# A change to a kernel

A Trainium2 kernel in Tile for eight cores. Each change is traced through the code before it is run; then its result is given, and at the end why.

## The inputs

From the reference program:

~~~python
D_MODEL = 1024
BATCH = 1
SEQ = 512
DEPTH = 2
DEC_BATCH = 1
DEC_SEQ = 512
PAST_LEN = 128
N_META = 16
GRID_W = 64
Q_BLOCK = 128
RMS_EPS = 1e-6
ROPE_THETA = 10000.0
MLA_HEADS = 4
MLA_Q_RANK = 384
MLA_KV_RANK = 256
MLA_NOPE = 128
MLA_ROPE = 64
MLA_V = 128
MLA_QK = MLA_NOPE + MLA_ROPE
CONV_DIM = D_MODEL // 2
CONV_WIDTH = 3
IN0_SPLITS = (MLA_Q_RANK, MLA_KV_RANK, MLA_ROPE, CONV_DIM, CONV_DIM, CONV_DIM)
IN0_DIM = MLA_Q_RANK + MLA_KV_RANK + MLA_ROPE + 3 * CONV_DIM
MIX0_DIM = MLA_HEADS * MLA_V + CONV_DIM
GQA_Q_HEADS = 8
GQA_KV_HEADS = 2
GQA_GROUP = GQA_Q_HEADS // GQA_KV_HEADS
GQA_HEAD_DIM = 128
AXIAL_DIM = GQA_HEAD_DIM // 2
IN1_DIM = (GQA_Q_HEADS + 2 * GQA_KV_HEADS) * GQA_HEAD_DIM
MIX1_DIM = GQA_Q_HEADS * GQA_HEAD_DIM
FFN_HIDDEN = ((8 * D_MODEL + 3 * 256 - 1) // (3 * 256)) * 256
N_EVEN = (DEPTH + 1) // 2
N_ODD = DEPTH // 2
kernel_name = 'hybrid_mla_conv_gqa_axial_encoder'
_drawn_inputs = setup_float32
def setup_float32(seed: int = 0) -> dict:
    key = jax.random.key(0)
    ks = jax.random.split(key, 22)
    def dense(k, shape, fan_in):
        return jax.random.normal(k, shape, jnp.float32) * fan_in ** -0.5
    def gain(k, shape):
        return 1.0 + 0.02 * jax.random.normal(k, shape, jnp.float32)
    return {
        'x_prompt': jax.random.normal(ks[0], (BATCH, SEQ, D_MODEL), jnp.float32),
        'x_sample': jax.random.normal(ks[1], (DEC_BATCH, DEC_SEQ, D_MODEL), jnp.float32),
        'meta_tokens': jax.random.normal(ks[2], (N_META, D_MODEL), jnp.float32),
        'mix_norm_g': gain(ks[3], (DEPTH, D_MODEL)),
        'ffn_norm_g': gain(ks[4], (DEPTH, D_MODEL)),
        'mla_w_in': dense(ks[5], (N_EVEN, D_MODEL, IN0_DIM), D_MODEL),
        'mla_q_a_g': gain(ks[6], (N_EVEN, MLA_Q_RANK)),
        'mla_kv_a_g': gain(ks[7], (N_EVEN, MLA_KV_RANK)),
        'mla_w_uq': dense(ks[8], (N_EVEN, MLA_Q_RANK, MLA_HEADS * MLA_QK), MLA_Q_RANK),
        'mla_w_ukv': dense(ks[9], (N_EVEN, MLA_KV_RANK, MLA_HEADS * (MLA_NOPE + MLA_V)), MLA_KV_RANK),
        'mla_q_g': gain(ks[10], (N_EVEN, MLA_QK)),
        'mla_k_g': gain(ks[11], (N_EVEN, MLA_QK)),
        'conv_w': dense(ks[12], (N_EVEN, CONV_WIDTH, CONV_DIM), CONV_WIDTH),
        'even_w_out': dense(ks[13], (N_EVEN, MIX0_DIM, D_MODEL), MIX0_DIM),
        'gqa_w_qkv': dense(ks[14], (N_ODD, D_MODEL, IN1_DIM), D_MODEL),
        'gqa_q_g': gain(ks[15], (N_ODD, GQA_HEAD_DIM)),
        'gqa_k_g': gain(ks[16], (N_ODD, GQA_HEAD_DIM)),
        'odd_w_out': dense(ks[17], (N_ODD, MIX1_DIM, D_MODEL), MIX1_DIM),
        'ffn_w1': dense(ks[18], (DEPTH, D_MODEL, FFN_HIDDEN), D_MODEL),
        'ffn_w3': dense(ks[19], (DEPTH, D_MODEL, FFN_HIDDEN), D_MODEL),
        'ffn_w2': dense(ks[20], (DEPTH, FFN_HIDDEN, D_MODEL), FFN_HIDDEN),
    }
def setup_float32(seed=0):
    import zlib
    import numpy as np
    out = dict(_drawn_inputs(seed))
    spreads = {}
    factors = {'ffn_norm_g': 3.177,
     'mla_q_a_g': 8.0,
     'mla_kv_a_g': 8.0,
     'mla_q_g': 8.0,
     'mla_k_g': 8.0,
     'gqa_q_g': 24.251,
     'gqa_k_g': 23.796}
    for name, (base, spread) in spreads.items():
        noise = np.random.default_rng([zlib.crc32(name.encode()), seed]).standard_normal(out[name].shape)
        drawn = base * np.exp(spread * noise) if base else spread * noise
        out[name] = jnp.asarray(drawn.astype(out[name].dtype))
    for name, factor in factors.items():
        out[name] = (out[name] * factor).astype(out[name].dtype)
    return out
def setup_inputs():
    return {k: jnp.asarray(v).astype(jnp.bfloat16) for k, v in setup_float32(0).items()}
~~~

## The kernel

This version passes the check below. Parts that the changes do not touch are left out, as marked.

~~~python
import numpy as np
import ml_dtypes
from concourse import mybir, bass
from concourse.libnrt import PhysicalAddress, get_dma_mask_from_physical, logical_to_physical_core_id
BF = mybir.dt.bfloat16
F16 = mybir.dt.float16
F32 = mybir.dt.float32
ACT = mybir.ActivationFunctionType
ALU = mybir.AluOpType
AX = mybir.AxisListType
POOL = mybir.EngineType.Pool
EPS = 1e-6
SQ = 0.25
NW = 9
GROUP = [list(range(8))]
ALL = ("core_a", "core_b", "hbm")
def input_shard_spec():
    return {
        "x_prompt": (None, ALL, None),
        "x_sample": (None, ALL, None),
        "meta_tokens": (ALL, None),
        "ffn_w1": (None, None, "hbm"),
        "ffn_w3": (None, None, "hbm"),
        "ffn_w2": (None, "hbm", None),
    }
def _tables():
    def freqs(dim):
        return (np.float32(10000.0) ** (-np.arange(0, dim, 2, dtype=np.float32) / np.float32(dim))).astype(np.float32)
# ... lines 29 to 44 left out
def _consts():
    ident = np.eye(128, dtype=np.float32)
    perm = np.zeros((128, 128), np.float32)
    for i in range(128):
        perm[(i // 64) * 64 + (i % 64 + 32) % 64, i] = 1.0
    return np.concatenate([ident, perm], axis=1)
def pair_send(tc, cc, out_ap, in_ap, sem):
    n = 0
    for arm in tc.SwitchCoreId([POOL], n=128):
        ph = logical_to_physical_core_id(arm.logical ^ 1, 0, trn_type="TRN2")
        pa = PhysicalAddress.from_phys(ph)
        mask = get_dma_mask_from_physical(arm.pa.phys, ph)
        n = bin(mask).count("1")
        cc.remote_dma(out_ap, in_ap, remote_sem=sem, pid=pa.pnc, routing_id=pa.rid, dma_engine_mask=mask)
    return n
def root_send(tc, cc, out, in_ap, sem):
    n = 0
    for arm in tc.SwitchCoreId([POOL], n=128):
        r = arm.logical % 8
        ph = logical_to_physical_core_id(arm.logical - r, 0, trn_type="TRN2")
        pa = PhysicalAddress.from_phys(ph)
        mask = get_dma_mask_from_physical(arm.pa.phys, ph)
        if arm.logical < 8:
            n += bin(mask).count("1")
        cc.remote_dma(out[:, r, :], in_ap, remote_sem=sem, pid=pa.pnc, routing_id=pa.rid, dma_engine_mask=mask)
    return n
def kernel(tc, ins, outs):
    nc = tc.nc
    with (
        tc.sbuf_pool(name="one", bufs=1) as one,
        tc.sbuf_pool(name="wp", bufs=1) as wp,
        tc.sbuf_pool(name="tmp", bufs=2) as tmp,
        tc.psum_pool(name="ps", bufs=1) as ps,
    ):
        Kernel(tc, nc, ins, outs, one, wp, tmp, ps).run()
class Kernel:
    def __init__(self, tc, nc, ins, outs, one, wp, tmp, ps):
        self.tc, self.nc, self.ins, self.outs = tc, nc, ins, outs
        self.one, self.wp, self.tmp, self.ps = one, wp, tmp, ps
        self.wdma = []
        self.depth, self.hold = 3, None
        self.flip = 0
    def T(self, name, shape, dt, tag=None, bufs=1):
        return self.one.tile(shape, dt, name=name, tag=tag or name, bufs=bufs)
    def B(self, shape, dt, name):
        return self.tmp.tile(shape, dt, name=name, tag="big", bufs=8)
    def S2(self, dt=F32):
        return self.ps.tile([128, 2, 512 if dt == F32 else 1024], dt, name="pS", tag="S", bufs=2)
    def M(self, dt=F32):
        return self.ps.tile([128, 512 if dt == F32 else 1024], dt, name="pM", tag="M", bufs=4)
    def paced(self, ins):
        self.wdma.append(ins)
        if self.hold is not None:
            self.tc.add_manual_dep(
# ... lines 99 to 104 left out
        if len(self.wdma) > self.depth:
            self.tc.add_manual_dep(
# ... lines 107 to 109 left out
    def wload(self, name, src, k, width, tag="wc", parts=4):
        bufs = NW if tag == "wc" else 1
        t = self.wp.tile([128, k, width], BF, name=name, tag=tag, bufs=bufs)
        step = (k + parts - 1) // parts
        for a in range(0, k, step):
            b = min(k, a + step)
            self.paced(self.nc.sync.dma_start(out=t[:, a:b, :], in_=src[:, a:b, :]))
        return t
    def wcols(self, name, w2d, c0, c1, **kw):
        v = w2d.rearrange("(k p) n -> p k n", p=128)
        return self.wload(name, v[:, :, c0:c1], w2d.shape[0] // 128, c1 - c0, **kw)
    def load_ffn13(self, l, parts=(0, 1, 2)):
        w1, w3 = self.ins["ffn_w1"][l], self.ins["ffn_w3"][l]
        if parts[0] == 0:
            self.w1, self.w3 = [], []
        for i in parts:
            a, b = ((0, 512), (512, 1024), (1024, 1408))[i]
            self.w1.append(self.wcols(f"w1_{l}_{i}", w1, a, b))
            self.w3.append(self.wcols(f"w3_{l}_{i}", w3, a, b))
    def load_ffn2(self, l):
        v = self.ins["ffn_w2"][l].rearrange("(k p) n -> p k n", p=128)
        self.w2 = [self.wload(f"w2_{l}_{i}", v[:, a:b, :], b - a, 1024) for i, (a, b) in enumerate([(0, 4), (4, 8), (8, 11)])]
    def rstd(self, out, ss, n, eps=EPS, mul=1.0):
        self.nc.scalar.activation(out, ss, ACT.Ln, bias=eps / mul ** 2, scale=1.0 / n / mul ** 2)
        self.nc.scalar.activation(out, out, ACT.Exp, scale=-0.5)
    def mm(self, out, lhsT, rhs, start, stop):
        return self.nc.tensor.matmul(out, lhsT, rhs, start=bool(start), stop=bool(stop))
    def warm(self, n):
        p = self.M()
        for _ in range(n):
            self.mm(p[:], self.ones[:], self.fill[:], True, True)
    def run(self):
        nc, tc, ins = self.nc, self.tc, self.ins
        T, B, S2, M, mm = self.T, self.B, self.S2, self.M, self.mm
        V, A, G = nc.vector, nc.scalar, nc.gpsimd
        x01 = T("x01", [66, 2, 1024], BF, "hres", 2)
        xs = [x01[:, s, :] for s in range(2)]
        ident_b = T("identb", [128, 128], BF)
        c16 = T("c16", [128, 256], F16)
        cb = nc.inline_tensor(np.eye(128, dtype=np.float32).astype(ml_dtypes.bfloat16), name="cident")
        cf = nc.inline_tensor(_consts().astype(np.float16), name="cperm")
        ct = nc.inline_tensor(_tables(), name="ctab")
        rows0, rowsA, rowsB = T("rows0", [16, 128], BF), T("rowsA", [9, 128], BF), T("rowsB", [30, 128], BF)
        nc.sync.dma_start(out=xs[0][0:64, :], in_=ins["x_prompt"][0])
        nc.scalar.dma_start(out=ident_b[:], in_=cb[:, :])
# ... lines 155 to 164 left out
        wconv = [self.wcols(f"wconv{i}", win, 704 + 512 * i, 1216 + 512 * i) for i in (1, 2, 0)]
        self.depth = 3
        wout0 = [self.wcols(f"wo0_{i}", ins["even_w_out"][0], 512 * i, 512 * i + 512) for i in range(2)]
        self.load_ffn13(0)
        self.load_ffn2(0)
        nc.gpsimd.dma_start(out=rowsA[0:3, :], in_=ins["mla_q_a_g"].rearrange("o (k p) -> (o k) p", p=128))
        nc.gpsimd.dma_start(out=rowsA[3:5, :], in_=ins["mla_kv_a_g"].rearrange("o (k p) -> (o k) p", p=128))
        for i, nm in enumerate(["mla_q_g", "mla_k_g"]):
            nc.gpsimd.dma_start(out=rowsA[5 + 2 * i:6 + 2 * i, :], in_=ins[nm][:, 0:128])
            nc.gpsimd.dma_start(out=rowsA[6 + 2 * i:7 + 2 * i, :].rearrange("o (j c) -> o j c", j=2),
                                in_=ins[nm][:, 128:192].unsqueeze(1).to_broadcast([1, 2, 64]))
        nc.gpsimd.dma_start(out=c16[:], in_=cf[:, :])
        pid_g = nc.gpsimd.partition_id()
        tab = T("tab", [128, 4, 66], F32)
        nc.gpsimd.dma_start(out=tab[:].rearrange("p a b -> p (a b)"), in_=ct[bass.ds(pid_g, 1), :, :].rearrange("o p f -> (o p) f"))
        nc.gpsimd.dma_start(out=rowsB[0:16, :], in_=ins["ffn_norm_g"].rearrange("l (k p) -> (l k) p", p=128))
        nc.gpsimd.dma_start(out=rowsB[16:28, :], in_=ins["conv_w"].rearrange("o j (k p) -> (o j k) p", p=128))
        nc.gpsimd.dma_start(out=rowsB[28:29, :], in_=ins["gqa_q_g"][:, :])
        nc.gpsimd.dma_start(out=rowsB[29:30, :], in_=ins["gqa_k_g"][:, :])
        ones = self.ones = T("ones", [128, 128], BF)
        self.fill = T("fill", [128, 512], BF)
        V.memset(ones[:], 1.0)
        V.memset(self.fill[:], 0.0)
        omask = T("omask", [128, 2, 128], BF)
        V.memset(omask[:], 0.0)
        for i in range(2):
            V.memset(omask[64 * i:64 * i + 64, i, :], 1.0)
        eone = T("eone", [128, 128], BF)
        V.memset(eone[:], 1.5)
        self.ident = c16[:, 0:128]
        perm = c16[:, 128:256]
        self.pbuf = [T(f"pbuf{i}", [128, 640], F16) for i in range(3)]
        self.vk = T("vk", [128, 5, 128], F16)
        for t in self.pbuf:
            G.memset(t[:, 528:640], 0.0)
        G.memset(self.vk[:, 4, :], 0.0)
        sndA = T("sndA", [128, 3, 8, 66], F16, "snd1")
        sndB = T("sndB", [64, 2, 8, 66], F16, "snd2")
        rcvA = T("rcvA", [128, 3, 8, 66], F16)
        rcvB = T("rcvB", [128, 2, 8, 66], F16)
        G.memset(rcvB[64:128], 0.0)
        esnd = T("esnd", [128, 32], F32)
        ercv = T("ercv", [128, 8, 32], F32)
        orcv0 = T("orcv0", [128, 8, 66], F16)
        kvrcv = T("kvrcv", [128, 2, 8, 66], F16)
        qrcv = [T(f"qrcv{i}", [128, 8, 64], F16) for i in range(2)]
        orcv1 = [T(f"orcv1_{i}", [128, 8, 64], F16) for i in range(2)]
        hrcv = [T("hrcv0", [128, 8, 132], F16), T("hrcv1", [128, 8, 128], F16)]
        rrcv = [T("rrcv0", [128, 132], F32), T("rrcv1", [128, 128], F32)]
        prcv0 = [T(f"prcv0_{i}", [128, 4, 132], F16) for i in range(2)]
        cuts = [(0, 512), (512, 768), (768, 1024)]
        prcv1 = [T(f"prcv1_{i}", [128, b - a], F16) for i, (a, b) in enumerate(cuts)]
        frcv = [T(f"frcv{i}", [128, 8, b - a], BF) for i, (a, b) in enumerate(cuts)]
        shared = [rcvA, rcvB, ercv, orcv0, kvrcv, *qrcv, *orcv1, *hrcv, *rrcv, *prcv0, *prcv1, *frcv]
        def bc(ap, n):
            return ap.unsqueeze(1).to_broadcast([ap.shape[0], n, ap.shape[-1]])
        def cols(ap, n):
            return ap.rearrange("p (a c) -> p a c", c=n)
        hT = T("hT", [128, 8, 132], F32, "hres", 2)
        hTs = hT[:].rearrange("p k (s c) -> p k s c", s=2)
        with tc.collective(replica_groups=GROUP, shared_outs=[t[:] for t in shared], sems=24) as cc:
            sem = iter(cc.sems)
            def a2a(dst, src, pat):
                s = next(sem)
                i = cc.remote_dma_broadcast_einops(dst, src, remote_sem=s, rearrange=pat)
                return lambda: cc.wait_inc(s, i, acquire=[dst])
            wp = M()
            xp = [M(BF)[:].rearrange("p (k c) -> p k c", k=8) for s in range(2)]
            gp0 = M(BF)
            with tc.manual_schedule(engines={mybir.EngineType.PE}):
                for i, n in enumerate((6, 0, 5)):
                    for _ in range(n):
                        mm(wp[:], ones[:], self.fill[:], True, True)
                    if i < 2:
                        for k in range(8):
                            nc.tensor.transpose(xp[i][:, k, 0:66], xs[i][:, 128 * k:128 * k + 128], ident_b[0:66, 0:66])
                    if i == 0:
                        nc.tensor.transpose(gp0[:, 0:16], rows0[:], ident_b[0:16, 0:16])
            gt0 = T("gt0", [128, 16], F32)
            V.tensor_copy(gt0[:], gp0[:, 0:16])
            hi0 = T("hi0", [128, 8, 132], F16, "hn", 3)
            lo0 = T("lo0", [128, 8, 132], F16, "hn", 3)
            sq0 = B([128, 8, 132], BF, "sq0")
            hi0s, lo0s, sq0s = (t[:].rearrange("p k (s c) -> p k s c", s=2) for t in (hi0, lo0, sq0))
            g0b = gt0[:, 0:8].unsqueeze(2).to_broadcast([128, 8, 66])
            with tc.manual_schedule(engines={mybir.EngineType.DVE, mybir.EngineType.Activation}):
                for s in range(2):
                    for h in (slice(0, 4), slice(4, 8)):
                        V.tensor_tensor(hi0s[:, h, s, :], xp[s][:, h, 0:66], g0b[:, h, :], op=ALU.mult)
                    A.copy(hTs[:, :, s, :], xp[s][:, :, 0:66])
                for h in range(2):
                    A.activation(sq0[:, 4 * h:4 * h + 4, :], hT[:, 4 * h:4 * h + 4, :], ACT.Square)
                f0 = [B([128, 4, 132], F32, f"f0{h}") for h in range(2)]
                for h in range(2):
                    k = slice(4 * h, 4 * h + 4)
                    for c in ((slice(0, 66), slice(66, 132)) if h == 0 else (slice(0, 132),)):
                        V.tensor_tensor(f0[h][:, :, c], hT[:, k, c], gt0[:, k].unsqueeze(2).to_broadcast([128, 4, c.stop - c.start]), op=ALU.mult)
                        V.tensor_tensor(lo0[:, k, c], f0[h][:, :, c], hi0[:, k, c], op=ALU.subtract)
            def latent(dst, w, i, m, hx, j, last=2):
                for k in range(8):
                    mm(dst, w[:, k, 128 * i:128 * i + m], hx[:, k, :], i == 0 and j == 0 and k == 0, i == last and j == 1 and k == 7)
            lk, lq = M(), M()
            gA, gB = T("gA", [128, 9], F32), T("gB", [128, 30], F32)
            r0 = T("r0", [128, 132], F32)
            r02 = B([128, 132], F32, "r02")
            cqs = B([128, 3, 132], F32, "cqs")
            sqc = B([128, 3, 132], BF, "sqc")
            cks = B([128, 2, 132], F32, "cks")
            sqk = B([128, 2, 132], BF, "sqk")
            krt = B([64, 132], F32, "krt")
            wq_h = wuq[:].rearrange("p k (h e) -> p k h e", h=4)
            wkv_h = wukv[:].rearrange("p k (h e) -> p k h e", h=4)
            wqr = T("wqr", [128, 3, 4, 64], BF)
            G.tensor_copy(wqr[:], wq_h[:, :, :, 128:192])
            wqr2 = wqr[:].rearrange("p k h e -> p k (h e)")
            cu = T("cu", [128, 4, 2, 70], F16)
            gb = T("gb", [128, 4, 132], F32)
            gcs = T("gcs", [128, 4, 132], F32, "al1")
            krs = T("krs", [128, 132], F16)
            krg = T("krg", [128, 132], F16)
            for t in (krs, krg):
                G.memset(t[64:128, :], 0.0)
            krow = T("krow", [128, 128], F16)
            G.memset(krow[:], 1.0)
            G.memset(krow[64:65, :], 2.0 ** -10)
            G.memset(cu[:], 0.0)
            pair = lambda t: t[:].rearrange("p (b t) c -> p b (t c)", b=2)
            flat = lambda t, i: t[:, i].rearrange("p r c -> p (r c)")
            nb = lambda ap: ap.rearrange("p (a c) -> p a c", a=2)
            def split(src, nt, g0, name):
                gb = gA[:, g0:g0 + nt].unsqueeze(2).to_broadcast([128, nt, 132])
                hi, lo = T(f"lhi{name}", [128, nt, 132], F16), T(f"llo{name}", [128, nt, 132], F16)
                fg = B([128, nt, 132], F32, "fg")
                V.tensor_tensor(hi[:], src, gb, op=ALU.mult)
                V.tensor_tensor(fg[:], src, gb, op=ALU.mult)
                V.tensor_tensor(lo[:], fg[:], hi[:], op=ALU.subtract)
                return hi, lo
            def up(dst, w, parts, nk):
                n = 0
                for part in parts:
                    for k in range(nk):
                        mm(dst, w(k), part[:, k, :], n == 0, n == len(parts) * nk - 1)
                        n += 1
            def conv(part, z, t):
                for k in range(8):
                    mm(z[:, 132 * (t % 2):132 * (t % 2) + 132], wconv[part][:, k, 128 * t:128 * t + 128], hi0[:, k, :], k == 0, k == 7)
            E = mybir.EngineType
            with tc.manual_schedule(engines={E.PE, E.DVE, E.Activation}):
                for k in range(8):
                    for i in range(3):
                        mm(lq[:, 132 * i:132 * i + 132], wlq[:, k, 128 * i:128 * i + 128], hi0[:, k, :], i == 0 and k == 0, False)
                ssx = M()
                for k in range(8):
                    if k == 4:
                        for kk in range(8):
                            mm(ssx[:, 0:132], ones[:], sq0[:, kk, :], kk == 0, kk == 7)
                        self.rstd(r0[:], ssx[:, 0:132], 1024)
                    for i in range(3):
                        mm(lq[:, 132 * i:132 * i + 132], wlq[:, k, 128 * i:128 * i + 128], lo0[:, k, :], False, i == 2 and k == 7)
                gpA = M(BF)
                nc.tensor.transpose(gpA[:, 0:9], rowsA[:], ident_b[0:9, 0:9])
                A.copy(gA[:], gpA[:, 0:9])
                V.tensor_tensor(cqs[:], cols(lq[:, 0:396], 132), bc(r0[:], 3), op=ALU.mult)
                A.activation(sqc[:], cqs[:], ACT.Square)
                qh = T("lhiq", [128, 3, 132], F16)
                V.tensor_tensor(qh[:], cqs[:], gA[:, 0:3].unsqueeze(2).to_broadcast([128, 3, 132]), op=ALU.mult)
                for j, hx in enumerate((hi0, lo0)):
                    for i in (0, 2, 1):
                        m = 128 if i < 2 else 64
                        latent(lk[0:m, 132 * i:132 * i + 132], wlk, i, m, hx, j, 1)
                V.tensor_tensor(cks[:], cols(lk[:, 0:264], 132), bc(r0[:], 2), op=ALU.mult)
                A.activation(sqk[:], cks[:], ACT.Square)
                V.tensor_tensor(krt[:], lk[0:64, 264:396], r0[0:64, :], op=ALU.mult)
                khl = split(cks[:], 2, 3, "k")
                for t in range(3):
                    mm(ssx[:, 132:264], ones[:], sqc[:, t, :], t == 0, t == 2)
                eq = T("eq", [128, 132], BF)
                qrs, qrg = T("qrs", [128, 264], F16), T("qrg", [128, 264], F16)
                rk, sv, wk = (B([128, 132], F32, nm) for nm in ("rk", "sv", "wk"))
                rotk = T("rotk", [64, 132], F32)
                rot = T("rotq", [128, 264], F32, "al3")
                t2, t2k = B([128, 264], F32, "t2"), B([64, 132], F32, "t2k")
                sqn, sqkn = B([128, 2, 264], F16, "sqn"), B([128, 2, 264], F16, "sqkn")
                rq, rkn = B([128, 2, 264], F32, "rq"), B([128, 2, 264], F32, "rkn")
                gpB = M(BF)
                qn, kn = [M()], [M()]
                qn.append(M())
                kn.append(M())
                qp = S2()
                def nope(raw, w, parts, nk, pr):
                    for h in (2 * pr, 2 * pr + 1):
                        up(raw[pr][:, 132 * (h % 2):132 * (h % 2) + 132], lambda k: w[:, k, h, 0:128], parts, nk)
                for pr in range(2):
                    up(qp[:, 0, 132 * pr:132 * pr + 132], lambda k: wqr2[:, k, 128 * pr:128 * pr + 128], (qh,), 3)
                nope(qn, wq_h, (qh,), 3, 0)
                for t in range(2):
                    mm(ssx[:, 264:396], ones[:], sqk[:, t, :], t == 0, t == 1)
                nope(qn, wq_h, (qh,), 3, 1)
                nc.tensor.transpose(gpB[:, 0:30], rowsB[:], ident_b[0:30, 0:30])
                A.activation(qrg[:], qp[:, 0, 0:264], ACT.Copy, scale=gA[:, 6:7])
                A.activation(rk[:], ssx[:, 264:396], ACT.Ln, bias=EPS, scale=1.0 / 256)
                A.activation(wk[:], ssx[:, 264:396], ACT.Copy, bias=EPS * SQ * SQ, scale=SQ * SQ / 256)
                A.activation(eq[:], ssx[:, 132:264], ACT.Copy, scale=EPS / 384 * SQ * SQ, bias=0.0)
                A.activation(krs[64:65, :], ssx[64:65, 264:396], ACT.Copy, scale=192 * EPS / 256 * SQ * SQ * 2.0 ** 10, bias=0.0)
                A.activation(qrs[:], qp[:, 0, 0:264], ACT.Square, scale=SQ)
                A.activation(sqn[:, 0], qn[0][:, 0:264], ACT.Square, scale=SQ)
                A.copy(gB[:], gpB[:, 0:30])
                A.activation(sqn[:, 1], qn[1][:, 0:264], ACT.Square, scale=SQ)
                A.activation(sv[:], rk[:], ACT.Exp, scale=0.5)
                A.activation(rk[:], rk[:], ACT.Exp, scale=-0.5)
                G.tensor_scalar(krg[0:64, :], krt[:], gA[0:64, 8:9], None, op0=ALU.mult)
                kr2 = B([64, 132], F32, "kr2")
                G.tensor_tensor(kr2[:], krt[:], krt[:], op=ALU.mult)
                G.tensor_tensor(krs[0:64, :], kr2[:], wk[0:64, :], op=ALU.mult)
                mm(qp[:, 1, 264:396], perm, krg[:], True, False)
                mm(qp[:, 1, 0:264], perm, qrg[:], False, True)
                V.tensor_tensor(cols(t2k[:], 66), cols(qp[0:64, 1, 264:396], 66), bc(tab[0:64, 1, :], 2), op=ALU.mult)
                V.tensor_tensor(cols(t2[:], 66), cols(qp[:, 1, 0:264], 66), bc(tab[:, 1, :], 4), op=ALU.mult)
                G.tensor_tensor(cols(rotk[:], 66), cols(krg[0:64, :], 66), bc(tab[0:64, 0, :], 2), op=ALU.mult)
                G.tensor_tensor(cols(rot[:], 66), cols(qrg[:], 66), bc(tab[:, 0, :], 4), op=ALU.mult)
                G.tensor_tensor(rotk[:], rotk[:], t2k[:], op=ALU.add)
                G.tensor_tensor(rotk[:], rotk[:], sv[0:64, :], op=ALU.mult)
                V.tensor_tensor(rot[:], rot[:], t2[:], op=ALU.add)
                G.tensor_tensor(r02[:], r0[:], r0[:], op=ALU.mult)
                nope(kn, wkv_h, khl, 2, 0)
                nope(kn, wkv_h, khl, 2, 1)
                for pr in range(2):
                    A.activation(sqkn[:, pr], kn[pr][:, 0:264], ACT.Square, scale=SQ)
                ssq = S2()
                for pr in range(2):
                    for hh in range(2):
                        c = slice(132 * hh, 132 * hh + 132)
                        mm(ssq[:, pr, c], ones[:], sqn[:, pr, c], True, False)
                        mm(ssq[:, pr, c], omask[:, hh, :], qrs[:, 132 * pr:132 * pr + 132], False, False)
                        mm(ssq[:, pr, c], eone[:], eq[:], False, True)
                A.activation(rq[:], ssq[:, :, 0:264], ACT.Ln, bias=EPS * EPS * 192, scale=1.0 / (SQ * SQ))
                ssk = S2()
                for pr in range(2):
                    for hh in range(2):
                        c = slice(132 * hh, 132 * hh + 132)
                        mm(ssk[:, pr, c], ones[:], sqkn[:, pr, c], True, False)
                        mm(ssk[:, pr, c], krow[:], krs[:], False, True)
                A.activation(rkn[:], ssk[:, :, 0:264], ACT.Ln, bias=EPS * EPS, scale=1.0 / (192 * SQ * SQ))
                A.activation(rq[:], rq[:], ACT.Exp, scale=-0.5)
                A.activation(rkn[:], rkn[:], ACT.Exp, scale=-0.5)
                vn = S2()
                for h in range(4):
                    up(vn[:, h // 2, 132 * (h % 2):132 * (h % 2) + 132], lambda k: wkv_h[:, k, h, 128:256], khl[:1], 2)
                for pr in range(2):
                    c = slice(264 * pr, 264 * pr + 264)
                    V.scalar_tensor_tensor(flat(sndA, 0)[:, c], qn[pr][:, 0:264], gA[:, 5:6], rq[:, pr, :], op0=ALU.mult, op1=ALU.mult)
                sBq = sndB[:, 0].rearrange("p (pr hh s) c -> p pr hh (s c)", pr=2, hh=2)
                for hh in range(2):
                    q = slice(64 * hh, 64 * hh + 64)
                    (G, V)[hh].tensor_tensor(sBq[:, :, hh, :], nb(rot[q, :]), rq[q, :, 132 * hh:132 * hh + 132], op=ALU.mult)
                for pr in range(2):
                    c = slice(264 * pr, 264 * pr + 264)
                    V.scalar_tensor_tensor(flat(sndA, 1)[:, c], kn[pr][:, 0:264], gA[:, 7:8], rkn[:, pr, :], op0=ALU.mult, op1=ALU.mult)
                    G.tensor_tensor(cols(flat(sndB, 1)[:, c], 132), bc(rotk[:], 2), cols(rkn[0:64, pr, :], 132), op=ALU.mult)
                V.tensor_tensor(flat(sndA, 2).rearrange("p (b h c) -> p b h c", b=2, h=2), vn[:, :, 0:264].rearrange("p b (h c) -> p b h c", h=2),
                                rk[:].unsqueeze(1).unsqueeze(1).to_broadcast([128, 2, 2, 132]), op=ALU.mult)
                gw = T("gw", [128, 12], F32)
                V.tensor_copy(gw[:], gB[:, 16:28])
                wB = a2a(rcvB[0:64], sndB[:], "R p f S c -> S p f R c")
                wA = a2a(rcvA[:, 0:2], sndA[:, 0:2], "R p f S c -> S p f R c")
                wV = a2a(rcvA[:, 2], sndA[:, 2], "R p S c -> S p R c")
                z0 = S2()
                for t in range(4):
                    conv(0, z0[:, t // 2], t)
                V.tensor_tensor(gcs[:].rearrange("p (b t) c -> p b t c", b=2), z0[:, :, 0:264].rearrange("p b (t c) -> p b t c", t=2),
                                r02[:].unsqueeze(1).unsqueeze(1).to_broadcast([128, 2, 2, 132]), op=ALU.mult)
                z1 = [M(), M()]
                for b in range(2):
                    for t in (2 * b, 2 * b + 1):
                        conv(1, z1[b], t)
                    c4 = cu[:, 2 * b:2 * b + 2]
                    z4 = z1[b][:, 0:264].rearrange("p (t s c) -> p t s c", t=2, s=2)
                    g4 = gcs[:, 2 * b:2 * b + 2, :].rearrange("p t (s c) -> p t s c", s=2)
                    V.tensor_tensor(c4[:, :, :, 1:65], z4[:, :, :, 0:64], g4[:, :, :, 0:64], op=ALU.mult)
                    V.tensor_tensor(c4[:, :, :, 67:69], z4[:, :, :, 64:66], g4[:, :, :, 64:66], op=ALU.mult)
            dg01 = T("dg01", [128, 2, 4, 128], BF, "al0")
            dg = [dg01[:, 0], dg01[:, 1], T("dg2", [128, 4, 128], BF)]
            for j in range(3):
                G.tensor_tensor(dg[j][:], bc(self.ident, 4), gw[:, 4 * j:4 * j + 4].unsqueeze(2).to_broadcast([128, 4, 128]), op=ALU.mult)
            z2 = []
            def conv2(half):
                z2.append(M())
                for t in (2 * half, 2 * half + 1):
                    conv(2, z2[half], t)
            def gate(b):
                V.tensor_tensor(gb[:, 2 * b:2 * b + 2, :], cols(z2[b][:, 0:264], 132), bc(r0[:], 2), op=ALU.mult)
            conv2(0)
            gate(0)
            ev = esnd[:].rearrange("p (t s e) -> p t s e", t=4, s=2)
            for e, pos in enumerate((1, 64, 67, 68)):
                G.tensor_copy(ev[:, :, :, e], cu[:, :, :, pos])
            s3 = next(sem)
            i3 = cc.remote_dma_broadcast_einops(ercv[:], esnd[:], remote_sem=s3, repeat="R p f -> S p R f")
            wA()
            wB()
            wV()
            yc = T("yc", [128, 4, 132], F16)
            def conv_tail():
                cc.wait_inc(s3, i3, acquire=[ercv[:]])
                evp = T("evp", [128, 10, 4, 2, 4], F32, "al2")
                G.memset(evp[:], 0.0)
                G.tensor_copy(evp[:, 1:9].rearrange("p r t s e -> p r (t s e)"), ercv[:])
                G.tensor_copy(evp[:, 0, :, :, 1], evp[:, 8, :, :, 3])
                G.tensor_copy(evp[:, 9, :, :, 2], evp[:, 1, :, :, 0])
                for (off, src), pos in zip(((0, 1), (2, 0), (0, 3), (2, 2)), (0, 65, 66, 69)):
                    G.tensor_copy(cu[:, :, :, pos], evp[:, bass.ds(pid_g + off, 1), :, :, src].rearrange("p o t s -> p (o t) s"))
            conv_tail()
            yp = []
            def conv_pe(b):
                if b == 0:
                    yp.append(S2())
                for i in range(2):
                    t = 2 * b + i
                    for j in range(3):
                        mm(yp[0][:, b, 136 * i:136 * i + 136], dg[j][:, t, :], cu[:, t, :, j:j + 68], j == 0, j == 2)
            def conv_out(b):
                y4 = yc[:].rearrange("p t (s c) -> p t s c", s=2)
                g4 = gb[:].rearrange("p t (s c) -> p t s c", s=2)
                y = yp[0][:, b, 0:272].rearrange("p (t s c) -> p t s c", t=2, s=2)
                t = slice(2 * b, 2 * b + 2)
                V.tensor_tensor(y4[:, t, :, 0:64], y[:, :, :, 0:64], g4[:, t, :, 0:64], op=ALU.mult)
                V.tensor_tensor(y4[:, t, :, 64:66], y[:, :, :, 66:68], g4[:, t, :, 64:66], op=ALU.mult)
            osnd0 = T("osnd0", [128, 528], F16, "osnd")
            fl = lambda t, i: t[:, i].rearrange("p r c -> p (r c)")
            wo = []
            def out0(last):
                if last:
                    wo.append(a2a(orcv0[:], osnd0[:].rearrange("p (s c) -> p s c", s=8), "R p S c -> S p R c"))
            self.attention("a0", [([fl(rcvA, 0)], fl(rcvA, 1)), ([fl(rcvB, 0)], fl(rcvB, 1))], fl(rcvA, 2), 528, osnd0, 5, lambda g: out0(True),
                           {"fill": lambda: conv2(1), 0: lambda: gate(1), "c3": lambda: conv_pe(0), "c4": lambda: conv_pe(1),
                            4: lambda: conv_out(0), "end": lambda: conv_out(1)})
            h1 = T("h1", [128, 8, 132], F32, "hres", 2)
            hg = T("hg0", [128, 8, 132], F16, "hn", 3)
            sqh = B([128, 8, 132], BF, "sqh")
            pj = [M(), M(), M()]
            where = lambda o: pj[o // 3][:, 132 * (o % 3):132 * (o % 3) + 132]
            with tc.manual_schedule(engines={mybir.EngineType.DVE}):
                for k in range(4, 8):
                    for o in range(8):
                        mm(where(o), wout0[o // 4][:, k, 128 * (o % 4):128 * (o % 4) + 128], yc[:, k - 4, :], k == 4 and o % 3 == 0, False)
                wo[0]()
                for o0, o1 in ((0, 3), (3, 6), (6, 8)):
                    for o in range(o0, o1):
                        for h in range(4):
                            mm(where(o), wout0[o // 4][:, h, 128 * (o % 4):128 * (o % 4) + 128], fl2(orcv0, h), False, h == 3 and o == o1 - 1)
                    pv = cols(pj[o0 // 3][:, 0:132 * (o1 - o0)], 132)
                    self.land(h1, hT[:, o0:o1, :], pv, hg, sqh, gB[:, 0:8], o0, o1, 132)
            w2 = self.w2
            g = self.ffn_hidden(cc, sem, hg, self.fold(sqh, ((0, 3), (3, 6), (6, 8)), 132), hrcv[0], rrcv[0], 132)
            psnd = [T(f"psnd0_{i}", [128, 4, 132], F16, f"al{i + 2}") for i in range(2)]
            waits = []
            for half in range(2):
                for b in range(2):
                    p = M()
                    self.ffn_tiles(p, b, half, g["P"], w2)
                    A.copy(psnd[half][:, 2 * b:2 * b + 2, :], cols(p[:, 0:264], 132))
                s5 = next(sem)
                i5 = pair_send(tc, cc, prcv0[half][:], psnd[half][:], s5)
                waits.append((s5, i5, prcv0[half]))
            wqkv = [self.wcols(f"wqkv{i}", ins["gqa_w_qkv"][0], 512 * i, 512 * i + 512) for i in (2, 0, 1)]
            wout1 = [self.wcols(f"wo1_{i}", ins["odd_w_out"][0], 512 * i, 512 * i + 512) for i in range(2)]
            self.w1, self.w3 = [self.wcols("w1_1_0", ins["ffn_w1"][1], 0, 512)], []
            h1b = T("h1b", [128, 8, 132], F32, "hres", 2)
            hq = T("hg1", [128, 8, 132], F16, "hn", 3)
            sqb = B([128, 8, 132], BF, "sqb")
            for half in range(2):
                s5, i5, pr = waits[half]
                cc.wait_inc(s5, i5, acquire=[pr[:]])
                sl = slice(4 * half, 4 * half + 4)
                G.tensor_tensor(h1[:, sl, :], h1[:, sl, :], pr[:], op=ALU.add)
            for half in range(2):
                for b in range(2):
                    p = M()
                    self.ffn_tiles(p, b, half, g["O"], w2)
                    o0 = 4 * half + 2 * b
                    self.land(h1b, h1[:, o0:o0 + 2, :], cols(p[:, 0:264], 132), hq, sqb, gt0[:, 8:16], o0, o0 + 2, 132)
            sqb2 = self.fold(sqb, ((0, 2), (2, 4), (4, 6), (6, 8)), 132)
            kvsnd = T("kvsnd", [128, 2, 8, 66], F16, "snd1")
            qsnd2 = T("qsnd", [128, 2, 8, 64], F16, "snd2")
            qsnd = [qsnd2[:, a] for a in range(2)]
            hqs = hq[:].rearrange("p k (s c) -> p k s c", s=2)
            r1 = B([128, 132], F32, "r1")
            e1 = T("e1", [128, 132], BF)
            e1q = e1[:].rearrange("p (s c) -> p s c", s=2)
            q4 = [t.rearrange("p (v j s) c -> p v j (s c)", v=2, j=2) for t in qsnd]
            kv6 = kvsnd[:].rearrange("p f (v j s) c -> p f j v (s c)", v=2, j=2)
            def head_a(raw, n, cw, grow, later=False):
                sq = B([128, 512], F16, "hs1")
                A.activation(sq[:, 0:n], raw, ACT.Square, scale=SQ)
                gq = B([128, 512], F16, "hg1")
                A.activation(gq[:, 0:n], raw, ACT.Copy, scale=gB[:, grow:grow + 1])
                xs, xc = B([128, 512], F16, "hx1"), B([128, 512], F16, "hc1")
                def products():
                    V.tensor_tensor(cols(xs[:, 0:n], cw), cols(gq[:, 0:n], cw), bc(tab[:, 3, 0:cw], n // cw), op=ALU.mult)
                    G.tensor_tensor(cols(xc[:, 0:n], cw), cols(gq[:, 0:n], cw), bc(tab[:, 2, 0:cw], n // cw), op=ALU.mult)
                if not later:
                    products()
                return sq, xs, xc, products
            def head_b(h, pp):
                (sq, xs, xc, _), n, cw, mul, out, shape = h
                mm(pp[:, 0:n], ones[:], sq[:, 0:n], True, False)
                ne = n // (2 * cw)
                for i in range(ne):
                    mm(pp[:, 2 * cw * i:2 * cw * (i + 1)], ones[:], e1q[:, :, 0:cw], False, i == ne - 1)
                r = B([128, 512], F32, "hr1")
                self.rstd(r[:, 0:n], pp[:, 0:n], 128 * SQ * SQ, EPS * EPS, mul)
                return r
            def head_c(h, r):
                (sq, xs, xc, _), n, cw, mul, out, shape = h
                pm1 = M()
                mm(pm1[:, 0:n], perm, xs[:, 0:n], True, False)
                mm(pm1[:, 0:n], self.ident, xc[:, 0:n], False, True)
                shp = lambda ap: ap.rearrange(shape[0], **shape[1])
                return lambda: V.tensor_tensor(out, shp(pm1[:, 0:n]), shp(r[:, 0:n]), op=ALU.mult)
            E = mybir.EngineType
            with tc.manual_schedule(engines={E.PE, E.DVE, E.Activation}):
# ... lines 586 to 591 left out
                def raw_mm(u, raw, js):
                    a, v = u // 2, u % 2
                    for j in js:
                        for k in range(8):
                            c = 256 * j + 128 * a
                            mm(raw[:, 128 * j:128 * j + 128], wqkv[1 + v][:, k, c:c + 128], hqs[:, k, :, 0:64], k == 0, k == 7)
                def unit(u, raw):
                    return (head_a(raw[:, 0:256], 256, 64, 28, u == 3), 256, 64, 128 ** -0.5, q4[u // 2][:, u % 2], ("p (j x) -> p j x", dict(j=2)))
                uk = (head_a(kv[0][:, 0:264], 264, 66, 29), 264, 66, 1.0, kv6[:, 0, 0], ("p (v x) -> p v x", dict(v=2)))
                ssx = M()
                for k, t in enumerate(sqb2):
                    mm(ssx[:, 0:132], ones[:], t, k == 0, k == len(sqb2) - 1)
                A.activation(e1[:], ssx[:, 0:132], ACT.Copy, scale=EPS / 1024 * SQ * SQ, bias=0.0)
                self.rstd(r1[:], ssx[:, 0:132], 1024)
                raw = M()
                raw_mm(0, raw, (0,))
# ... lines 608 to 637 left out
            def third():
                self.hold, self.held = head_c(u3, r3[0])(), self.depth
                wq.append(a2a(qrcv[1][:], qsnd[1], "R p S c -> S p R c"))
                wq[1]()
                self.w3.append(self.wcols("w3_1_0", self.ins["ffn_w3"][1], 0, 512))
                self.load_ffn13(1, (1, 2))
                self.load_ffn2(1)
                self.warm(2)
            osnd1 = T("osnd1", [128, 2, 512], F16, "osnd")
            wo = []
            def out1(gi):
                wo.append(a2a(orcv1[gi][:], osnd1[:, gi].rearrange("p (s c) -> p s c", s=8), "R p S c -> S p R c"))
# ... lines 650 to 653 left out
            hf = T("hf", [128, 8, 128], F16, "hn", 3)
            sqf = B([128, 8, 128], BF, "sqf")
            h1v = h1b[:].rearrange("p k (s c) -> p k s c", s=2)
            pj = [M(), M(), M(), M()]
# ... lines 658 to 671 left out
            def down(which, i):
# ... lines 673 to 682 left out
                else:
# ... lines 684 to 686 left out
                    cc.wait_inc(*waits1[i], acquire=[prcv1[i][:]])
                    fs = T(f"fsnd{i}", [128, b - a], BF)
                    V.tensor_tensor(fs[:], p[:, 0:b - a], prcv1[i][:], op=ALU.add)
                    s10 = next(sem)
# ... lines 691 to 703 left out
    def land(self, h, res, pv, hg, sq, gain, o0, o1, N):
        nc = self.nc
        hv = h[:, o0:o1, :]
        if len(pv.shape) == 4:
            nc.vector.tensor_tensor(hv.rearrange("p o (s c) -> p o s c", s=2), res, pv, op=ALU.add)
        else:
            nc.vector.tensor_tensor(hv, res, pv, op=ALU.add)
        nc.vector.tensor_tensor(hg[:, o0:o1, :], hv, gain[:, o0:o1].unsqueeze(2).to_broadcast([128, o1 - o0, N]), op=ALU.mult)
        nc.scalar.activation(sq[:, o0:o1, :], hv, ACT.Square)
    def fold(self, sq, pieces, N):
        G = self.nc.gpsimd
        w = pieces[0][1] - pieces[0][0]
        acc, out = self.B([128, w, N], F32, "acc"), self.B([128, w, N], BF, "accb")
        G.tensor_tensor(acc[:], sq[:, 0:w, :], sq[:, w:2 * w, :], op=ALU.add)
        for a, b in pieces[2:-1]:
            G.tensor_tensor(acc[:], acc[:], sq[:, a:b, :], op=ALU.add)
        a, b = pieces[-1]
        if b - a < w:
            G.tensor_copy(out[:, b - a:w, :], acc[:, b - a:w, :])
        G.tensor_tensor(out[:, 0:b - a, :], acc[:, 0:b - a, :], sq[:, a:b, :], op=ALU.add)
        return [out[:, i, :] for i in range(w)]
    def ffn_hidden(self, cc, sem, hg, sq, hr, rr, N):
        nc, mm = self.nc, self.mm
# ... lines 727 to 733 left out
        for who, gi in [(t[0], int(t[1])) for t in plan.split()]:
# ... lines 735 to 741 left out
                for x, w in enumerate((self.w1, self.w3)):
# ... lines 743 to 745 left out
                    if first and x == 1:
                        ss = self.S2()
                        for k, t in enumerate(sq):
                            mm(ss[:, 0, 0:N], self.ones[:], t, k == 0, k == len(sq) - 1)
                        self.rstd(r["O"][:], ss[:, 0, 0:N], 1024)
                        i2 = pair_send(self.tc, cc, rr[:], r["O"][:], s2)
# ... lines 752 to 759 left out
        self.tc.add_manual_dep(pl.ins, si.ins.name, mybir.DependencyInfo(mybir.DependencyClass.NoSync, mybir.DependencyReason.DATA),
                               reason="table")
        return gs
    def ffn_tiles(self, p, b, half, g, w2):
        for i in range(2):
            c = 512 * half + 256 * b + 128 * i
            for j in range(11):
                self.mm(p[:, 132 * i:132 * i + 132], w2[j // 4][:, j % 4, c:c + 128], g[:, j, :], j == 0, j == 10)
    def attention(self, name, qk, vT, nq, osnd, per, done, hooks):
        nc, mm = self.nc, self.mm
        V, A = nc.vector, nc.scalar
# ... lines 771 to 774 left out
        def scores(t):
            n = width(t)
            S = self.S2()
            for j in range(2):
                for i, (q, k) in enumerate(qk):
                    mm(S[0:n, j, 0:264], q[t // 4 if len(q) > 1 else 0][:, 128 * (t % 4 if len(q) > 1 else t):][:, 0:n], k[:, 264 * j:264 * j + 264], i == 0, i == len(qk) - 1)
            st[t] = S
        def maxes(t):
            n = width(t)
            S = st[t]
            m = self.tmp.tile([128, 4], F32, name="st", tag="st", bufs=6)
            V.tensor_reduce(m[0:n, 1:2], S[0:n, :, 0:264], axis=AX.XY, op=ALU.max, negate=True)
            st[t] = (S, m)
        def exps(t):
            n = width(t)
            S, m = st[t]
            Pt = self.pbuf[t % 3]
            A.activation(Pt[0:n, 0:528].rearrange("p (a b) -> p a b", a=2), S[0:n, :, 0:264], ACT.Exp, bias=m[0:n, 1:2],
                         accum_out=m[0:n, 2:3])
            st[t] = (m, Pt)
        def recip(t):
            n = width(t)
            m, Pt = st[t]
            r = self.tmp.tile([128, 1], F16, name="sr", tag="sr", bufs=4)
            with nc.allow_low_precision(reason="one rounding of a softmax row's factor to fp16"):
                V.reciprocal(r[0:n], m[0:n, 2:3])
            rs[t] = r
        def transp(t):
            n = width(t)
            m, Pt = st[t]
            tp = self.M(F16)
            for kt in range(5):
                nc.tensor.transpose(tp[:, 128 * kt:128 * kt + n], Pt[0:n, 128 * kt:128 * kt + 128], self.ident[0:n, 0:n])
            st[t] = tp
        def copy(t):
            n = width(t)
            tp = st[t][:].rearrange("p (k q) -> p k q", k=8)
            pT = self.B([128, 5, 128], F16, "pT")
            if t % 2:
                V.tensor_copy(pT[:, :, 0:n], tp[:, 0:5, 0:n])
            else:
                A.copy(pT[:, :, 0:n], tp[:, 0:5, 0:n])
            st[t] = pT
# ... lines 818 to 835 left out
            def evict():
                if end:
                    V.tensor_tensor(osnd[:, 256 * b:256 * b + o0 + n], o[:, 0:o0 + n], r[:, 0:o0 + n], op=ALU.mult)
                if t % per == per - 1 or t == nt - 1:
                    done(t // per)
            return evict
        rs = {}
        E = mybir.EngineType
# ... lines 844 to 887 left out
def fl2(t, h):
    return t[:, 2 * h:2 * h + 2, :].rearrange("p r c -> p (r c)")
~~~

## The check

Each version is built for the chip and then run in the instruction-level simulator with its race detector on. The run must end, and the outputs must be finite and agree with the reference within bounds. A version can fail by a data race, a semaphore race, a deadlock, NaN or inf, wrong values, a read of memory that it has not written, or a refusal by the build. The simulator fills memory that was never written with NaN and refuses most reads of bytes that still belong to an earlier tile. Tile gives a tile its slot at its first write; tiles of one tag take their slots in the order in which the code first writes them, while other ready work may be reordered; a deadlock over slots is found when the kernel is built.

## Change 1, to the kernel above

~~~diff
--- before.py
+++ after.py
@@ -332,13 +332,14 @@
                     for i in (0, 2, 1):
                         m = 128 if i < 2 else 64
                         latent(lk[0:m, 132 * i:132 * i + 132], wlk, i, m, hx, j, 1)
+                for t in range(3):
+                    mm(ssx[:, 132:264], ones[:], sqc[:, t, :], t == 0, t == 2)
+                eq = T("eq", [128, 132], BF)
+                A.activation(eq[:], ssx[:, 132:264], ACT.Copy, scale=EPS / 384 * SQ * SQ, bias=0.0)
                 V.tensor_tensor(cks[:], cols(lk[:, 0:264], 132), bc(r0[:], 2), op=ALU.mult)
                 A.activation(sqk[:], cks[:], ACT.Square)
                 V.tensor_tensor(krt[:], lk[0:64, 264:396], r0[0:64, :], op=ALU.mult)
                 khl = split(cks[:], 2, 3, "k")
-                for t in range(3):
-                    mm(ssx[:, 132:264], ones[:], sqc[:, t, :], t == 0, t == 2)
-                eq = T("eq", [128, 132], BF)
                 qrs, qrg = T("qrs", [128, 264], F16), T("qrg", [128, 264], F16)
                 rk, sv, wk = (B([128, 132], F32, nm) for nm in ("rk", "sv", "wk"))
                 rotk = T("rotk", [64, 132], F32)
@@ -362,16 +363,13 @@
                 nope(qn, wq_h, (qh,), 3, 1)
                 nc.tensor.transpose(gpB[:, 0:30], rowsB[:], ident_b[0:30, 0:30])
                 A.activation(qrg[:], qp[:, 0, 0:264], ACT.Copy, scale=gA[:, 6:7])
+                A.activation(qrs[:], qp[:, 0, 0:264], ACT.Square, scale=SQ)
                 A.activation(rk[:], ssx[:, 264:396], ACT.Ln, bias=EPS, scale=1.0 / 256)
                 A.activation(wk[:], ssx[:, 264:396], ACT.Copy, bias=EPS * SQ * SQ, scale=SQ * SQ / 256)
-                A.activation(eq[:], ssx[:, 132:264], ACT.Copy, scale=EPS / 384 * SQ * SQ, bias=0.0)
                 A.activation(krs[64:65, :], ssx[64:65, 264:396], ACT.Copy, scale=192 * EPS / 256 * SQ * SQ * 2.0 ** 10, bias=0.0)
-                A.activation(qrs[:], qp[:, 0, 0:264], ACT.Square, scale=SQ)
                 A.activation(sqn[:, 0], qn[0][:, 0:264], ACT.Square, scale=SQ)
                 A.copy(gB[:], gpB[:, 0:30])
                 A.activation(sqn[:, 1], qn[1][:, 0:264], ACT.Square, scale=SQ)
-                A.activation(sv[:], rk[:], ACT.Exp, scale=0.5)
-                A.activation(rk[:], rk[:], ACT.Exp, scale=-0.5)
                 G.tensor_scalar(krg[0:64, :], krt[:], gA[0:64, 8:9], None, op0=ALU.mult)
                 kr2 = B([64, 132], F32, "kr2")
                 G.tensor_tensor(kr2[:], krt[:], krt[:], op=ALU.mult)
@@ -383,20 +381,23 @@
                 G.tensor_tensor(cols(rotk[:], 66), cols(krg[0:64, :], 66), bc(tab[0:64, 0, :], 2), op=ALU.mult)
                 G.tensor_tensor(cols(rot[:], 66), cols(qrg[:], 66), bc(tab[:, 0, :], 4), op=ALU.mult)
                 G.tensor_tensor(rotk[:], rotk[:], t2k[:], op=ALU.add)
-                G.tensor_tensor(rotk[:], rotk[:], sv[0:64, :], op=ALU.mult)
                 V.tensor_tensor(rot[:], rot[:], t2[:], op=ALU.add)
                 G.tensor_tensor(r02[:], r0[:], r0[:], op=ALU.mult)
-                nope(kn, wkv_h, khl, 2, 0)
-                nope(kn, wkv_h, khl, 2, 1)
-                for pr in range(2):
-                    A.activation(sqkn[:, pr], kn[pr][:, 0:264], ACT.Square, scale=SQ)
                 ssq = S2()
-                for pr in range(2):
+                def ssqs(pr):
                     for hh in range(2):
                         c = slice(132 * hh, 132 * hh + 132)
                         mm(ssq[:, pr, c], ones[:], sqn[:, pr, c], True, False)
                         mm(ssq[:, pr, c], omask[:, hh, :], qrs[:, 132 * pr:132 * pr + 132], False, False)
                         mm(ssq[:, pr, c], eone[:], eq[:], False, True)
+                nope(kn, wkv_h, khl, 2, 0)
+                A.activation(sqkn[:, 0], kn[0][:, 0:264], ACT.Square, scale=SQ)
+                A.activation(sv[:], rk[:], ACT.Exp, scale=0.5)
+                G.tensor_tensor(rotk[:], rotk[:], sv[0:64, :], op=ALU.mult)
+                ssqs(0)
+                nope(kn, wkv_h, khl, 2, 1)
+                A.activation(sqkn[:, 1], kn[1][:, 0:264], ACT.Square, scale=SQ)
+                ssqs(1)
                 A.activation(rq[:], ssq[:, :, 0:264], ACT.Ln, bias=EPS * EPS * 192, scale=1.0 / (SQ * SQ))
                 ssk = S2()
                 for pr in range(2):
@@ -405,6 +406,7 @@
                         mm(ssk[:, pr, c], ones[:], sqkn[:, pr, c], True, False)
                         mm(ssk[:, pr, c], krow[:], krs[:], False, True)
                 A.activation(rkn[:], ssk[:, :, 0:264], ACT.Ln, bias=EPS * EPS, scale=1.0 / (192 * SQ * SQ))
+                A.activation(rk[:], rk[:], ACT.Exp, scale=-0.5)
                 A.activation(rq[:], rq[:], ACT.Exp, scale=-0.5)
                 A.activation(rkn[:], rkn[:], ACT.Exp, scale=-0.5)
                 vn = S2()
~~~

### Trace

1. The diff, hunk by hunk.
 - Hunk 1: the three `ssx[:, 132:264]` matmuls, the allocation of `eq` and its ACT write move up, ahead of `cks`, `sqk`, `krt`, `split`.
 - Hunk 2: `qrs` moves up on ACT; the old `eq` line goes; both Exps on `rk` (`sv`, and `rk` in place) leave.
 - Hunk 3: `ssq` is wrapped in `ssqs(pr)`, and its halves interleave with `nope(kn, ...)`; `sv` and the `rotk` multiply land after `sqkn[:, 0]`.
 - Hunk 4: in-place `rk` Exp now follows the `rkn` Ln. No shape, send or semaphore changes; tags involved are "big" (8), "M" (4), "S" (2).

2. Inputs of the early `ssx` group. `sqc` is written by `A.activation(sqc[:], cqs[:], ACT.Square)`, still above. `cqs` needs the finished `lq` and `r0`. PE reaches the group after the `lk` passes, which need neither `eq` nor `cks`. `start` at t=0 clears the bank's written bits but not the data; columns 0:132 form a closed group and `rstd` reads them earlier. Columns 264:396 open later with their own start. No two groups in the bank are open together.

3. Does ACT reading `ssx` for `eq` collide with PE? The next PE write to that bank is 264:396, and Tile orders same-bank pairs of two engines. ACT order is `sqc`, `eq`, `sqk`; PE order is group 132, then group 264, which needs `sqk`. Every edge points forward, so there is no cycle.

4. Value of `rk`. Ln writes it; `sv` Exp(0.5) reads it; the in-place Exp(-0.5) comes afterwards in ACT's fixed order. Is any reader of the final `rk` now too early? Its only printed reader is the `flat(sndA, 2)` multiply, below hunk 4. Both `sv` and the final `rk` keep their values.

5. `rotk`: the add of `t2k`, then the multiply by `sv`, which is traced after `sv`'s write; `flat(sndB, 1)` reads it later. `qrs` reads `qp[:, 0]`, while the `perm` matmuls write bank `qp[:, 1]`: separate banks.

6. "M" slots by first write: `lq`, `ssx`, `gpA`, `lk`, then `qn[0]`, `qn[1]`, `gpB`, `kn[0]`, `kn[1]`. The last two need two of four banks while `qn` holds two. `ssx` is freed by ACT's `rk`, `wk`, `krs` reads, and `gpB` by `A.copy(gB[:], gpB[:, 0:30])`; both precede `sqkn[:, 0]` on ACT. "S": `qp`, `ssq`, then `ssk` takes `qp`'s slot after the V reads into `t2k`, `t2`. Order unchanged.

7. "big" slots: the first-write order does change. New order: `rk`, `wk`, `sqn`, `kr2`, `t2k`, `t2`, `r02`, `sqkn`, `sv`, `rq`, `rkn`. Could eight slots lock? At `r02` at most `krt`, `rk`, `wk`, `sqn`, `kr2`, `t2k`, `t2`, `r02` live: eight, with `sqk` freed by the 264 group. `sqkn` needs one release: the Pool `krs` product frees `wk`, `kr2` and `krt` (with `krg`), and depends on nothing later. At `sv`: `rk`, `sqn`, `r02`, `sqkn`, `sv` make five. `rq` and `rkn` bring seven, even with `sv` and `sqn` still held. `t2k` and `t2` are freed by adds that no longer sit behind `sv`. It fits.

8. PE against ACT by hand. PE: `kn[0]`, `ssqs(0)`, `kn[1]`, `ssqs(1)`, `ssk`. ACT: `sqn` 0, `gB`, `sqn` 1, `sqkn` 0, `sv`, `sqkn` 1, `rq` Ln, `rkn` Ln. `ssqs(0)` needs `sqn` 0, `qrs`, `eq`, all earlier on ACT; `sqkn` 1 needs `kn[1]`, behind `ssqs(0)`. No backward wait appears.

9. Accumulation in `ssqs`: for each pr and hh, start True, False, then stop. hh=0 closes before hh=1 clears the bank; pr selects another bank, and the `kn` matmuls between them write other tiles. `rq` Ln follows `ssqs(1)`, so all four column blocks are written. `ssqs` takes `pr` as a parameter and keeps `c` local; later loops set their own.

10. Weighing: no fault found. The riskiest new access is `sv`, with its late slot and its reading of `rk` before the in-place Exp; ACT's fixed order in the `manual_schedule` block and the count of five live slots close it. The forecast is a pass.

Verdict before the run: it passes the check (chance of passing: 93 in 100).

### Result

The version passed the check.

## Why change 1 passed

A near version read memory that it had not written, or went out of bounds:

~~~text
concourse.bass_interp.WorkerFailure: Worker process crashed during simulation: 1 (exit code 1), 2 (exit code 1), 3 (exit code 1), 4 (exit code 1), 5 (exit code 1), 6 (exit code 1), 7 (exit code 1), 8 (exit code 1)
Worker 1 raised RuntimeError: Attempt to read data for sbuf tensor sv_477 (id: 94) accessed memory that's potentially conflicting with
- wk_478 (line 90, id: 95)
(The other workers' errors are in this exception's `raised`, and on stderr.)
~~~

From that version to this one:

~~~diff
--- before.py
+++ after.py
@@ -382,5 +382,4 @@
                 G.tensor_tensor(cols(rot[:], 66), cols(qrg[:], 66), bc(tab[:, 0, :], 4), op=ALU.mult)
                 G.tensor_tensor(rotk[:], rotk[:], t2k[:], op=ALU.add)
-                G.tensor_tensor(rotk[:], rotk[:], sv[0:64, :], op=ALU.mult)
                 V.tensor_tensor(rot[:], rot[:], t2[:], op=ALU.add)
                 G.tensor_tensor(r02[:], r0[:], r0[:], op=ALU.mult)
@@ -395,4 +394,5 @@
                 A.activation(sqkn[:, 0], kn[0][:, 0:264], ACT.Square, scale=SQ)
                 A.activation(sv[:], rk[:], ACT.Exp, scale=0.5)
+                G.tensor_tensor(rotk[:], rotk[:], sv[0:64, :], op=ALU.mult)
                 ssqs(0)
                 nope(kn, wkv_h, khl, 2, 1)
~~~

The weak place is `sv`. Change 1 moves its only writer, `A.activation(sv[:], rk[:], ACT.Exp, scale=0.5)`, from before the rotary block to after `sqkn[:, 0]`. Its reader, `G.tensor_tensor(rotk[:], rotk[:], sv[0:64, :], op=ALU.mult)`, moves with it and stands on the next line.

In the near version that multiply stayed behind the add of `t2k`, ahead of the Exp. Tile derives dependencies from the order in which the code traces accesses, so a read traced before its writer gets no edge to it. The message says a read of `sv` met memory potentially conflicting with `wk`. Both carry the tag "big", so likely `sv` was given the slot that `wk` held and Pool read those bytes too soon. The two versions differ only in where this multiply stands.

The rule comes from the stated tracing behaviour and the message: a tile's write must be traced before its read. In the kernel before the change, the earlier `sv` Exp satisfied it.

`rk` also holds: its in-place `Exp` with `scale=-0.5` is later on ACT than the `sv` Exp and earlier than the `flat(sndA, 2)` multiply.

On a chip. No chip run of this version is shown, and a pass in the simulator leaves that open.

The trace in hindsight. The forecast was right. Step 5 decided it: the multiply is "traced after `sv`'s write", exactly the line the near version had misplaced. Step 10 then credits ACT's order and the slot count, which leave the Pool read unmentioned.

Step 7 has two loose phrases. "adds that no longer sit behind `sv`" is true of the order in which the "big" tiles are first written, where `sv` stood ahead of `t2k` and `t2` before the change, but not of the data: neither add reads `sv`, and before the change only the add of `t2`, on the Vector engine, was printed after the `sv` multiply. The `krs` product "frees `wk`, `kr2` and `krt`" is right only with the "(with `krg`)" that follows it: it reads `kr2` and `wk`, while `krt` is read by the `kr2` product, for which it waits, and by the `krg` scaling. The count of eight stands, and those of five and seven stand once the releases that the step names have happened. The pass settles that the "big" slots do not deadlock in this order.

To carry over. When a tile's only writer moves later in a Tile kernel, find every reader of that tile and check that each is still traced after the write, including readers on other engines such as Pool.
